# A change to a kernel

A Trainium2 kernel in Tile for eight cores. Each change is traced through the code before it is run; then its result is given, and at the end why.

## The inputs

From the reference program:

~~~python
D_MODEL = 1024
BATCH = 1
SEQ = 512
DEPTH = 2
CHUNK = 64
N_MIXERS = 4
N_A = len(range(0, DEPTH, N_MIXERS))
N_B = len(range(1, DEPTH, N_MIXERS))
N_C = len(range(2, DEPTH, N_MIXERS))
N_D = len(range(3, DEPTH, N_MIXERS))
EPS = 1e-6
Q_BLOCK = 128
MLA_HEADS = 16
MLA_NOPE = 64
MLA_ROPE = 32
MLA_QK = MLA_NOPE + MLA_ROPE
MLA_V = 64
MLA_Q_RANK = 384
MLA_KV_RANK = 256
ROPE_BASE = 10000.0
ML_HEADS = 4
ML_QK = D_MODEL // 8
ML_V = D_MODEL // 4
GATE_CAP = 15.0
GLA_HEADS = 4
GLA_K = D_MODEL // 8
GLA_V = D_MODEL // 4
GLA_GATE_RANK = 16
GLA_TAU = 16.0
CONV_WIDTH = 31
D_FF = 4 * D_MODEL
kernel_name = 'hybrid_streaming_encoder_block'
~~~

The reference program's inputs, by name, type and shape, before any split over the cores:

~~~text
x: bfloat16 [1, 512, 1024]
norm_mix: bfloat16 [2, 1024]
norm_ffn: bfloat16 [2, 1024]
mla_w_dq: bfloat16 [1, 1024, 384]
mla_q_norm: bfloat16 [1, 384]
mla_w_uq: bfloat16 [1, 384, 1536]
mla_w_dkv: bfloat16 [1, 1024, 288]
mla_kv_norm: bfloat16 [1, 256]
mla_w_ukv: bfloat16 [1, 256, 2048]
mla_q_gain: bfloat16 [1, 96]
mla_k_gain: bfloat16 [1, 96]
mla_w_o: bfloat16 [1, 1024, 1024]
mlstm_w_in: bfloat16 [1, 1024, 3072]
mlstm_w_if: bfloat16 [1, 1024, 8]
mlstm_b_if: bfloat16 [1, 8]
mlstm_head_norm: bfloat16 [1, 1024]
mlstm_w_o: bfloat16 [1, 1024, 1024]
gla_w_in: bfloat16 [0, 1024, 3072]
gla_w_a1: bfloat16 [0, 1024, 16]
gla_w_a2: bfloat16 [0, 16, 512]
gla_b_a: bfloat16 [0, 512]
gla_head_norm: bfloat16 [0, 1024]
gla_w_o: bfloat16 [0, 1024, 1024]
conv_w_pw1: bfloat16 [0, 1024, 2048]
conv_b_pw1: bfloat16 [0, 2048]
conv_w_dw: bfloat16 [0, 31, 1024]
conv_b_dw: bfloat16 [0, 1024]
conv_ln_g: bfloat16 [0, 1024]
conv_ln_b: bfloat16 [0, 1024]
conv_w_pw2: bfloat16 [0, 1024, 1024]
conv_b_pw2: bfloat16 [0, 1024]
ffn_w1: bfloat16 [2, 1024, 4096]
ffn_w2: bfloat16 [2, 4096, 1024]
~~~

## The kernel

This version passes the check below. Lines that stand in the diff are not repeated here, as marked.

~~~python
import numpy as np
import ml_dtypes
from concourse import mybir
import concourse.bass as bass
BF = mybir.dt.bfloat16
F16 = mybir.dt.float16
F32 = mybir.dt.float32
F32R = mybir.dt.float32r
ACT = mybir.ActivationFunctionType
ALU = mybir.AluOpType
AX = mybir.AxisListType
G8 = [list(range(8))]
ALL = ("core_a", "core_b", "hbm")
EPS = 1e-6
SYNC = mybir.DependencyInfo(mybir.DependencyClass.Sync, mybir.DependencyReason.DATA)
def input_shard_spec():
    return {
        "x": (None, ALL, None),
        "mla_w_uq": (None, None, ALL),
        "mla_w_ukv": (None, None, ALL),
        "ffn_w1": (None, None, ALL),
        "ffn_w2": (None, ALL, None),
    }
def _tables():
    half = 16
    inv = (10000.0 ** (-np.arange(half, dtype=np.float32) / np.float32(half))).astype(np.float32)
    ang = np.arange(512, dtype=np.float32)[:, None] * inv[None, :]
    cos, sin = np.cos(ang).T.astype(np.float32), np.sin(ang).T.astype(np.float32)
    cc = np.concatenate([cos, cos], 0)
    ss = np.concatenate([-sin, sin], 0)
# ... lines 31 to 41 stand in the diff
    c16[64:128, 0] = 1.0
    c16[0:64, 1, 0:64] = 1.0
    c16[64:128, 1, 64:128] = 1.0
    c16[64:96, 2] = 1.0
    pm = np.zeros((32, 160), np.float32)
    for c in range(96):
        pm[c % 32, c] = 1.0
# ... lines 49 to 55 stand in the diff
    qt_np, kt_np, sel_np, tri_np, c16_np, pm_np = _tables()
    qt_d = nc.inline_tensor(qt_np)
    kt_d = nc.inline_tensor(kt_np)
    sel_d = nc.inline_tensor(sel_np)
    f_d = nc.inline_tensor(np.concatenate([np.eye(128, dtype=np.float32), tri_np], 1))
    c16_d = nc.inline_tensor(c16_np)
    pm_d = nc.inline_tensor(pm_np)
    idb_d = nc.inline_tensor(np.eye(128).astype(ml_dtypes.bfloat16))
    with (
        tc.sbuf_pool(name="sb", bufs=1) as sb,
        tc.sbuf_pool(name="sc", bufs=1) as sc,
        tc.psum_pool(name="ps", bufs=7) as pp,
        tc.psum_pool(name="pw", bufs=1) as pw,
        tc.manual_schedule(engines={mybir.EngineType.PE}),
    ):
        def T(shape, dt, name):
            n = int(np.prod(shape[1:])) * (4 if dt in (F32, F32R) else 2)
            if name.startswith(KEEP) or n > 8192 or n <= 512:
                return sb.tile(shape, dt, name=name)
            if n > 2048:
                return sc.tile(shape, dt, name=name, tag="big", bufs=4)
            return sc.tile(shape, dt, name=name, tag="mid", bufs=20)
        def P(shape=(128, 512), dt=F32, name="b"):
            return pp.tile(list(shape), dt, name=name, tag="b")
        mm = nc.tensor.matmul
        V = nc.vector
        A = nc.scalar.activation
        def dma(o, i, after=None, eng=None):
            d = (eng or nc.sync).dma_start(out=o, in_=i)
            if after is not None:
                tc.add_manual_dep(d.ins, after.ins.name, SYNC, reason="load order")
            return d
        def kview(w):
            return w.rearrange("(k p) f -> p k f", p=128)
        x_sb = T([64, 1024], BF, "x_sb")
        dma(x_sb[:], ins["x"][0])
        gq = nc.gpsimd
        rowsA = T([16, 128], BF, "rowsA")
        dma(rowsA[:], ins["norm_mix"][:, :].rearrange("a (k f) -> (a k) f", f=128), eng=nc.scalar)
        idb = sb.tile([128, 128], BF, name="idb")
        dma(idb[:], idb_d[:, :])
        wdkv = T([128, 8, 288], BF, "wdkv")
        dma(wdkv[:], kview(ins["mla_w_dkv"][0]))
        wdq = T([128, 8, 384], BF, "wdq")
        dma(wdq[:], kview(ins["mla_w_dq"][0]))
        sm = T([1, 232], BF, "sm")
        dma(sm[:, 0:96], ins["mla_q_gain"][0:1, :], eng=gq)
        dma(sm[:, 112:208], ins["mla_k_gain"][0:1, :], eng=gq)
        rowsB = T([37, 128], BF, "rowsB")
        V.memset(rowsB[:], 0.0)
        dma(rowsB[32:35], ins["mla_q_norm"][0].rearrange("(k f) -> k f", f=128), eng=gq)
        dma(rowsB[35:37], ins["mla_kv_norm"][0].rearrange("(k f) -> k f", f=128), eng=gq)
        dma(rowsB[0:16], ins["norm_ffn"][:, :].rearrange("a (k f) -> (a k) f", f=128), eng=gq)
        dma(sm[:, 224:232], ins["mlstm_b_if"][0:1, :], eng=gq)
        pm = T([32, 160], F32, "pm")
        dma(pm[:], pm_d[:, :])
        pid = nc.sync.partition_id()
        head = nc.s_assert_within(pid >> 1, 0, 3, skip_runtime_bounds_check_because="the core index is below 8")
        ktab = T([64, 2, 64], F32, "ktab")
        dma(ktab[:], kt_d[bass.ds(pid, 1)].rearrange("o p c f -> (o p) c f"))
        sm2 = T([1, 128], BF, "sm2")
        dma(sm2[:], ins["mlstm_head_norm"][0:1, bass.ds(pid * 128, 128)])
        c16s = T([128, 3, 128], F16, "c16s")
        dma(c16s[:], c16_d[:, :, :])
        wukv = T([128, 2, 256], BF, "wukv")
        dma(wukv[:], kview(ins["mla_w_ukv"][0]))
        wuq = T([128, 3, 192], BF, "wuq")
        dma(wuq[:], kview(ins["mla_w_uq"][0]))
# ... lines 124 to 139 stand in the diff
        wrm = sb.tile([128, 512], BF, name="wrm")
        V.memset(wrm[:], 0.0)
        eps = T([128, 1], F32, "eps")
# ... lines 143 to 148 stand in the diff
        V.memset(msk[0:1, 1, 0:64], -1e30)
        ones_f = sb.tile([128, 512], F32, name="ones_f")
        nc.gpsimd.memset(ones_f[:], 1.0)
        wps = pw.tile([128, 512], F32, name="wps")
        def warm(n):
            for _ in range(n):
                mm(wps[:], ones_b[:], wrm[:], start=True, stop=True)
        def gb(c, n=64):
            return c.unsqueeze(2).to_broadcast([128, c.shape[1], n])
        def bm(t, n):
            return t.unsqueeze(1).to_broadcast([t.shape[0], n, t.shape[1]])
        def rstd_from(ms, out_t, n, scale):
            A(out_t, ms, ACT.Ln, bias=eps[0:n], scale=scale)
            A(out_t, out_t, ACT.Exp, scale=-0.5)
        def coll(outs_, n=1):
            return tc.collective(replica_groups=G8, shared_outs=outs_, sems=n)
        def bc(cc, s, o, i, pat, gather):
# ... lines 166 to 188 stand in the diff
            nc.tensor.transpose(xtp[:, k, :], x_sb[:, k * 128:(k + 1) * 128], idb[0:64, 0:64])
        xT = T([128, 8, 64], F32, "xT")
        V.tensor_copy(xT[:], xtp[:])
        colp = P((128, 16), BF)
        nc.tensor.transpose(colp[:], rowsA[:], idb[0:16, 0:16])
# ... lines 194 to 207 stand in the diff
        wuv = wuq[:].rearrange("p k (h c) -> p k h c", h=2)
        wkvv = wukv[:].rearrange("p k (h c) -> p k h c", h=2)
        wkn = T([128, 2, 2, 64], BF, "wkn")
        warm(8)
        krp0 = P((32, 64))
        for k in range(8):
            mm(krp0[:], wdkv[:, k, 256:288], hn0[:, k, :], start=k == 0, stop=k == 7)
        krs0 = T([32, 64], F32, "krs0")
        V.tensor_copy(krs0[:], krp0[:])
        dn = P((128, 5, 64))
        for m in (3, 4, 0, 1, 2):
            for k in range(8):
                w = wdq[:, k, m * 128:(m + 1) * 128] if m < 3 else wdkv[:, k, (m - 3) * 128:(m - 2) * 128]
                mm(dn[:, m, :], w, hn0[:, k, :], start=k == 0, stop=k == 7)
            if m == 4:
                krp = P((96, 2, 64))
                mm(krp[:, 0, :], pm[:, 0:96], krs0[:], start=True, stop=True)
                mm(krp[0:64, 1, :], pm[:, 96:160], krs0[:], start=True, stop=True)
                for r, o, a, n in ((0, 0, 64, 32), (0, 32, 80, 32), (0, 64, 0, 64), (1, 0, 176, 32), (1, 32, 176, 32),
                                   (1, 64, 112, 64), (2, 0, 192, 32), (2, 32, 192, 32), (3, 0, 224, 8)):
                    mm(scp[o:o + n, r:r + 1], sm[:, a:a + n], ones_b[0:1, 0:1], start=True, stop=True, tile_position=(0, o))
                mm(scp[:, 4:5], sm2[:], ones_b[0:1, 0:1], start=True, stop=True)
                colq = P((128, 37), BF)
                nc.tensor.transpose(colq[:], rowsB[:], idb[0:37, 0:37])
                col = T([128, 37], F32, "col")
                V.tensor_copy(col[:], colq[:])
                g_ffn = [col[:, 0:8], col[:, 8:16]]
        V.tensor_copy(sc_[0:64, 0:3], scp[0:64, 0:3])
        V.tensor_copy(sc_[64:128, 0:2], scp[64:128, 0:2])
        V.tensor_copy(sc_[0:8, 3:4], scp[0:8, 3:4])
        V.tensor_copy(sc_[:, 4:5], scp[:, 4:5])
        qgk = T([128, 1], F32, "qgk")
        V.tensor_copy(qgk[0:64], sc_[0:64, 0:1])
        V.tensor_tensor(qgk[64:128], sc_[64:128, 0:1], sc_[64:128, 1:2], ALU.mult)
        ktg = T([64, 2, 64], F32, "ktg")
        V.tensor_scalar(ktg[:, 0], ktab[:, 0], sc_[0:64, 1:2], None, ALU.mult)
        V.tensor_scalar(ktg[:, 1], ktab[:, 1], sc_[0:64, 2:3], None, ALU.mult)
        pay = T([128, 6, 64], F16, "pay")
        V.memset(pay[96:128, 5, :], 0.0)
        k1 = T([64, 64], F32, "k1")
        k2 = T([64, 64], F32, "k2")
        V.tensor_tensor(k1[:], krp[0:64, 0], ktg[:, 0], ALU.mult)
        V.tensor_tensor(k2[:], krp[0:64, 1], ktg[:, 1], ALU.mult)
        V.tensor_tensor(pay[0:64, 5], k1[:], k2[:], ALU.add)
        A(pay[64:96, 5], krp[64:96, 0], ACT.Square, scale=0.125)
        GA = T([128, 6, 512], F16, "GA")
        GAv = GA[:].rearrange("p c (r f) -> p c r f", r=8)
        with coll([GA[:]]) as cc:
            dsq = T([128, 5, 64], BF, "dsq")
            A(dsq[:], dn[:], ACT.Square)
            dms = P((128, 2, 64))
            for m in range(2):
                mm(dms[:, 1, :], ones_b[:], dsq[:, 3 + m, :], start=m == 0, stop=m == 1)
            for m in range(3):
                mm(dms[:, 0, :], ones_b[:], dsq[:, m, :], start=m == 0, stop=m == 2)
            drs = T([128, 2, 64], F32, "drs")
            A(drs[:, 0], dms[:, 0], ACT.Ln, bias=eps[:], scale=1.0 / 384)
            A(drs[:, 1], dms[:, 1], ACT.Ln, bias=eps[:], scale=1.0 / 256)
            A(drs[:], drs[:], ACT.Exp, scale=-0.5)
            dng = T([128, 5, 64], F32, "dng")
            V.tensor_tensor(dng[:], dn[:], gb(col[:, 32:37]), ALU.mult)
            V.tensor_tensor(pay[:, 0:3], dng[:, 0:3], bm(drs[:, 0], 3), ALU.mult)
            V.tensor_tensor(pay[:, 3:5], dng[:, 3:5], bm(drs[:, 1], 2), ALU.mult)
            inc = bc(cc, 0, GAv, pay[:], "R p c f -> S p c R f", True)
            cc.wait_inc(cc.sems[0], inc, acquire=[GA[:]])
        for o, a, n in ((64, 0, 64), (0, 64, 32), (32, 80, 16), (48, 64, 16)):
            V.tensor_copy(wq[:, :, :, o:o + n], wuv[:, :, :, a:a + n])
        V.tensor_copy(wkn[:], wkvv[:, :, :, 0:64])
        qtg = T([128, 512], F32, "qtg")
        V.tensor_scalar(qtg[:], qtab[:], qgk[:], None, ALU.mult)
        vt = T([128, 4, 2, 128], F16, "vt")
        nc.gpsimd.memset(vt[:, :, 0, 64:128], 1.0)
        nc.gpsimd.memset(vt[:, :, 1, 0:64], 1.0)
        warm(12)
        knp = P()
# ... lines 283 to 315 stand in the diff
        A(krs[:], kln[:], ACT.Exp, scale=-0.5)
# ... lines 317 to 338 stand in the diff
            mm(st[:, j * 128:(j + 1) * 128], msk[:, 0, :], msk[:, 1, :], start=False, stop=False)
            for i in range(j, 4):
                mm(st[:, i * 128:(i + 1) * 128], nms[h][:, i:i + 1].to_broadcast([128, 128]), idb[:], start=False, stop=i == 3)
            pt = T([128, 512], BF, f"pt{h}{j}")
            A(pt[:, j * 128:512], st[:, j * 128:512], ACT.Exp)
# ... lines 344 to 447 stand in the diff
                if m not in ys:
                    ys[m] = P()
                for k in ks:
                    mm(ys[m][:], w2s[i][:, k, m * 128:(m + 1) * 128], us[:, k, :], start=k == 0, stop=k == 3)
                if 3 in ks:
                    if m % 2:
                        A(part[:, m, :], ys[m][:], ACT.Copy)
                    else:
                        V.tensor_copy(part[:, m, :], ys[m][:])
            def y_send(pc):
                inc = bc(cc, pc, recv[:, pc], part[:, 2 * pc:2 * pc + 2, :].rearrange("p m (s f) -> p m s f", s=8), "R p m S f -> S p R m f", False)
                cc.wait_inc(cc.sems[pc], inc, acquire=[recv[:, pc]])
            def y_piece(pc):
                y_mm(2 * pc, range(4))
                y_mm(2 * pc + 1, range(4))
                y_send(pc)
            def s_piece(pc):
                acc = P((128, 2, 64))
                for r in range(8):
                    mm(acc[:], idb[:], recv[:, pc, r], start=r == 0, stop=r == 7)
                done(pc, acc, cc)
            for m in range(3):
                y_mm(m, range(3))
            for m in range(2):
                y_mm(m, (3,))
            y_send(0)
            y_mm(2, (3,))
            y_mm(3, range(4))
            y_send(1)
            y_piece(2)
# ... lines 478 to 640 stand in the diff
        rstd_from(st_[:], st_[:], 128, 1.0 / 256)
        un = T([128, 8, 64], F16, "un")
# ... lines 643 to 651 stand in the diff
        pend = []
        def done1(pc, acc, cc):
            s = slice(2 * pc, 2 * pc + 2)
            tmp = T([128, 2, 64], F32, f"tmp{pc}")
            V.tensor_tensor(tmp[:], acc[:], bm(r2[:], 2), ALU.mult)
            V.tensor_tensor(xb[:, s], tmp[:], x3[:, s], ALU.add)
            if pc:
                f_send(pc - 1, cc)
            if pc == 3:
                f_send(3, cc)
        def f_send(pc, cc):
            fp = P((64, 2, 128), BF)
            for m in range(2):
                nc.tensor.transpose(fp[:, m, :], xb[:, 2 * pc + m, :], idb[:])
# ... lines 666 to 672 stand in the diff
~~~

## The check

Each version is built for the chip and then run in the instruction-level simulator with its race detector on. The run must end, and the outputs must be finite and agree with the reference within bounds. A version can fail by a data race, a semaphore race, a deadlock, NaN or inf, wrong values, a read of memory that it has not written, or a refusal by the build. The simulator fills memory that was never written with NaN and refuses most reads of bytes that still belong to an earlier tile. Tile gives a tile its slot at its first write; tiles of one tag take their slots in the order in which the code first writes them, while other ready work may be reordered; a deadlock over slots is found when the kernel is built. The race detector takes semaphore waits and drains, with what follows from them, as order. Queue order serves between TensorE's matmuls and transposes, except in the row-tile case below; on another engine it does not order a compute instruction's write after an earlier compute instruction's read, whatever the distance. It also counts as data races, when nothing orders them, two engines on one PSUM bank and 32-partition quadrant, reads included; two matmuls from different row tiles of one tiling mode into one bank and quadrant; and two Pool instructions in which different Q7 cores both read or both write the same 16 partitions, the cores being counted from each operand's start partition. A wait on an engine's compute instruction covers its earlier compute instructions. Most reads of SBUF or PSUM bytes last written under another tensor's name are refused, padding included.

## Change 1, to the kernel above

~~~diff
--- before.py
+++ after.py
@@ -31,11 +31,13 @@
     qt = np.concatenate([cc, ss, np.ones((64, 512), np.float32)], 0) * np.float32(96.0 ** -0.5)
     kt = np.stack([np.concatenate([cc, cc], 0), np.concatenate([ss, ss], 0)], 1)
     kt = kt.reshape(64, 2, 8, 64).transpose(2, 0, 1, 3)
-    sel = np.zeros((4, 64, 2, 128), np.float32)
+    sel = np.zeros((4, 64, 3, 128), np.float32)
     for h in range(4):
         for g in range(2):
             sel[h, 4 * g + h, g] = 1.0
             sel[h, 32 + 4 * g + h, g] = 1.0
+        sel[h, 0, 2] = 1.0
+        sel[h, 32, 2] = 1.0
     tri = np.where(np.arange(128)[None, :] < np.arange(128)[:, None], 1e30, 0.0).astype(np.float32)
     c16 = np.zeros((128, 3, 128), np.float16)
     c16[0:32, 0] = 1.0
@@ -49,7 +51,7 @@
     for c in range(64):
         pm[(c + 16) % 32, 96 + c] = 1.0
     return np.ascontiguousarray(qt), np.ascontiguousarray(kt), sel.astype(np.float16), tri, c16, pm
-KEEP = ("x_sb", "wdq", "wdkv", "wuq", "wukv", "wq", "wkn", "wo0", "wo1", "w1_", "w2_", "win", "qtab", "qtg", "ones", "x1", "x2", "x3", "sm", "rows", "xT", "vt", "xof", "fo")
+KEEP = ("mG", "gG", "x_sb", "wdq", "wdkv", "wuq", "wukv", "wq", "wkn", "wo0", "wo1", "w1_", "w2_", "win", "qtab", "qtg", "ones", "x1", "x2", "x3", "sm", "rows", "xT", "vt", "xof", "fo")
 def kernel(tc, ins, outs):
     nc = tc.nc
     out = outs[0]
@@ -124,16 +126,15 @@
         qtab = T([128, 512], F32, "qtab")
         dma(qtab[:], qt_d[:, :])
         wo0 = T([128, 8, 1024], BF, "wo0")
-        wo1 = T([128, 8, 1024], BF, "wo1")
-        w1s = [T([128, 8, 512], BF, f"w1_{i}") for i in range(2)]
+        wo1 = wo0
+        w1s = [T([128, 8, 512], BF, "w1_")] * 2
         w2s = [T([128, 4, 1024], BF, f"w2_{i}") for i in range(2)]
         win = T([128, 4, 8, 128], BF, "win")
         wif = T([128, 8, 8], BF, "wif")
-        sel = T([64, 2, 128], F16, "sel")
+        sel = T([64, 3, 128], F16, "sel")
         fcon = T([128, 256], F32, "fcon")
         idf, tri = fcon[:, 0:128], fcon[:, 128:256]
         dma(wif[:], kview(ins["mlstm_w_if"][0]))
-        dma(w1s[0][:], kview(ins["ffn_w1"][0]))
         nc.scalar.preload_act_table_set("natural_log_exp_and_others")
         ones_b = sb.tile([128, 128], BF, name="ones_b")
         V.memset(ones_b[:], 1.0)
@@ -143,6 +144,10 @@
         V.memset(eps[:], EPS)
         one1 = T([128, 1], F32, "one1")
         V.memset(one1[:], 1.0)
+        ln256 = T([128, 1], F32, "ln256")
+        V.memset(ln256[:], float(np.log(256.0)))
+        m15 = T([128, 1], F32, "m15")
+        V.memset(m15[:], -15.0)
         msk = T([128, 2, 128], BF, "msk")
         V.memset(msk[:], 0.0)
         V.memset(msk[0:1, 0, 64:128], 1.0)
@@ -166,23 +171,29 @@
             kw = {"repeat": pat} if gather else {"rearrange": pat}
             return cc.remote_dma_broadcast_einops(o, i, remote_sem=cc.sems[s], **kw)
         class RowNorm:
-            def __init__(self, xf, g, tag):
-                self.xf, self.g, self.tag = xf, g, tag
+            def __init__(self, xf, tag):
+                self.xf, self.tag = xf, tag
                 self.sq = T([128, 8, 64], BF, "sq" + tag)
-                self.xg = T([128, 8, 64], F32, "xg" + tag)
                 self.ms = None
             def square(self, a, b):
                 A(self.sq[:, a:b], self.xf[:, a:b], ACT.Square)
-                V.tensor_tensor(self.xg[:, a:b], self.xf[:, a:b], gb(self.g[:, a:b]), ALU.mult)
             def sums(self, a, b):
                 if self.ms is None:
-                    self.ms = P((128, 64))
+                    self.bank = P()
+                    self.ms = self.bank[:, 0:64]
                 for k in range(a, b):
-                    mm(self.ms[:], ones_b[:], self.sq[:, k, :], start=k == 0, stop=k == 7)
-            def rstd(self):
-                rs = T([128, 64], F32, "rs" + self.tag)
-                rstd_from(self.ms[:], rs[:], 128, 1.0 / 1024)
-                return rs
+                    mm(self.ms, ones_b[:], self.sq[:, k, :], start=k == 0, stop=k == 7)
+            def logms(self):
+                lm = T([128, 64], F32, "lm" + self.tag)
+                A(lm[:], self.ms, ACT.Ln, bias=eps[:], scale=1.0 / 1024)
+                return lm
+        def scaled_gain(g, lm, tag):
+            c = T([128, 64], F32, "c" + tag)
+            nc.gpsimd.tensor_scalar(c[:], lm[:], 0.0, -0.5, ALU.max, ALU.mult)
+            A(c[:], c[:], ACT.Exp)
+            gc = T([128, 8, 64], F32, "gc" + tag)
+            nc.gpsimd.tensor_tensor(gc[:], gb(g), bm(c[:], 8), ALU.mult)
+            return gc
         warm(6)
         xtp = P((128, 8, 64), BF)
         for k in range(8):
@@ -194,14 +205,19 @@
         colA = T([128, 16], F32, "colA")
         V.tensor_copy(colA[:], colp[:])
         g_mix = [colA[:, 0:8], colA[:, 8:16]]
-        rn = RowNorm(xT, g_mix[0], "0")
+        rn = RowNorm(xT, "0")
         rn.square(0, 8)
+        xg0 = T([128, 8, 64], F32, "xg0")
+        V.tensor_tensor(xg0[:], xT[:], gb(g_mix[0]), ALU.mult)
         rn.sums(0, 8)
-        rs0 = rn.rstd()
+        lm0 = rn.logms()
+        rs0 = T([128, 64], F32, "rs0")
+        A(rs0[:], lm0[:], ACT.Exp, scale=-0.5)
         hn0 = T([128, 8, 64], F16, "hn0")
-        V.tensor_tensor(hn0[:], rn.xg[:], bm(rs0[:], 8), ALU.mult)
-        V.tensor_copy(sm[:, 96:112], sm[:, 64:80])
-        V.tensor_copy(sm[:, 208:224], sm[:, 176:192])
+        i_hn = V.tensor_tensor(hn0[:], xg0[:], bm(rs0[:], 8), ALU.mult)
+        for o, a in ((96, 64), (208, 176)):
+            d = V.tensor_copy(sm[:, o:o + 16], sm[:, a:a + 16])
+            tc.add_manual_dep(d.ins, i_hn.ins.name, SYNC, reason="order")
         scp = P((128, 5))
         sc_ = T([128, 5], F32, "sc_")
         wq = T([128, 3, 2, 128], BF, "wq")
@@ -283,33 +299,24 @@
         for k in range(2):
             i_kn = mm(knp[:], wkn[:, k].rearrange("p h c -> p (h c)"), GA[:, 3 + k, :], start=k == 0, stop=k == 1)
         dma(wo0[:], kview(ins["mla_w_o"][0]), after=i_kn)
-        dma(w2s[0][:], kview(ins["ffn_w2"][0]), after=i_kn)
+        dma(w1s[0][:], kview(ins["ffn_w1"][0]), after=i_kn)
         ksq = T([128, 512], F16, "ksq")
         A(ksq[:], knp[:], ACT.Square, scale=0.125)
-        qps, qns, qTs = [], [], []
-        def qproj(h):
+        qns, qsqs, qTs = [], [], []
+        for h in range(2):
             qp = P()
             for k in range(3):
                 mm(qp[:], wq[:, k, h, :], GA[:, k, :], start=k == 0, stop=k == 2)
-            qps.append(qp)
             qsq = T([128, 512], F16, f"qsq{h}")
             A(qsq[:], qp[:], ACT.Square, scale=0.125)
-            qn = T([128, 512], F32, f"qn{h}")
+            qsqs.append(qsq)
+            qn = T([128, 512], F32R, f"qn{h}")
             V.tensor_tensor(qn[:], qp[:], qtg[:], ALU.mult)
             qns.append(qn)
-            return qsq
-        def qnorm(h, qsq):
-            qms = P()
-            mm(qms[:], c16s[:, 0, :], qsq[:], start=True, stop=True)
-            qrs = T([128, 512], F32, f"qrs{h}")
-            rstd_from(qms[:], qrs[:], 128, 64.0 / 96)
-            qT = T([128, 512], F32R, f"qT{h}")
-            qTs.append(qT)
-            return lambda: V.tensor_tensor(qT[:], qns[h][:], qrs[:], ALU.mult)
-        qsq0 = qproj(0)
-        kms = P()
-        mm(kms[:], c16s[:, 2, :], GA[:, 5, :], start=True, stop=False)
-        mm(kms[:], c16s[:, 1, :], ksq[:], start=False, stop=True)
+            if h == 0:
+                kms = P()
+                mm(kms[:], c16s[:, 2, :], GA[:, 5, :], start=True, stop=False)
+                mm(kms[:], c16s[:, 1, :], ksq[:], start=False, stop=True)
         kln = T([128, 512], F32, "kln")
         A(kln[:], kms[:], ACT.Ln, bias=eps[:], scale=64.0 / 96)
         krs = T([128, 512], F32, "krs")
@@ -317,22 +324,41 @@
         kTs = [T([128, 512], F32R, f"kT{h}") for h in range(2)]
         V.tensor_tensor(kTs[0][64:128], knp[0:64], krs[0:64], ALU.mult)
         V.tensor_tensor(kTs[0][0:64], GA[0:64, 5, :], krs[0:64], ALU.mult)
-        q0 = qnorm(0, qsq0)
-        q0()
-        qsq1 = qproj(1)
         krx = T([64, 512], F32, "krx")
-        A(krx[:], kln[64:128], ACT.Exp, scale=-0.5)
+        nc.gpsimd.tensor_copy(krx[:], krs[64:128])
+        nc.gpsimd.tensor_tensor(kTs[1][0:64], GA[0:64, 5, :], krx[:], ALU.mult)
+        qms = P()
+        mm(qms[:], c16s[:, 0, :], qsqs[0][:], start=True, stop=True)
+        qcp = P((128, 8))
+        for h in range(2):
+            for i in range(4):
+                mm(qcp[:, 4 * h + i:4 * h + i + 1], qsqs[h][:, i * 128:(i + 1) * 128], c16s[:, 0, 0:1], start=True, stop=True)
+        vp = P((128, 4, 128))
+        for b in range(4):
+            for k in range(2):
+                mm(vp[:, b, :], GA[:, 3 + k, b * 128:(b + 1) * 128], wkvv[:, k, :, 64:128], start=k == 0, stop=k == 1)
+        qrs = [T([128, 512], F32, f"qrs{h}") for h in range(2)]
+        qrc = T([128, 8], F32, "qrc")
+        A(qrs[0][:], qms[:], ACT.Ln, bias=eps[:], scale=64.0 / 96)
+        A(qrc[:], qcp[:], ACT.Ln, bias=eps[:], scale=64.0 / 96)
+        A(qrs[0][:], qrs[0][:], ACT.Exp, scale=-0.5)
+        A(qrc[:], qrc[:], ACT.Exp, scale=-0.5)
         V.tensor_tensor(kTs[1][64:128], knp[64:128], krs[64:128], ALU.mult)
-        nc.gpsimd.tensor_tensor(kTs[1][0:64], GA[0:64, 5, :], krx[:], ALU.mult)
-        q1 = qnorm(1, qsq1)
+        nmr = [T([128, 4], F32, f"nmr{h}") for h in range(2)]
         nms = [T([128, 4], BF, f"nm{h}") for h in range(2)]
         pts = [[None] * 4, [None] * 4]
-        def s_max(h, i):
-            s = P()
-            n = (i + 1) * 128
-            mm(s[:, 0:n], qTs[h][:, i * 128:n], kTs[h][:, 0:n], start=True, stop=False)
-            mm(s[:, i * 128:n], msk[:, 1, :], msk[:, 0, :], start=False, stop=True)
-            V.tensor_reduce(nms[h][:, i:i + 1], s[:, 0:n], AX.X, ALU.max, negate=True)
+        def s_max(h):
+            for i in range(4):
+                s = P()
+                n = (i + 1) * 128
+                mm(s[:, 0:n], qns[h][:, i * 128:n], kTs[h][:, 0:n], start=True, stop=False)
+                mm(s[:, i * 128:n], msk[:, 1, :], msk[:, 0, :], start=False, stop=True)
+                V.tensor_reduce(nmr[h][:, i:i + 1], s[:, 0:n], AX.X, ALU.max, negate=True)
+            V.tensor_tensor(nms[h][:], nmr[h][:], qrc[:, 4 * h:4 * h + 4], ALU.mult)
+        def q_norm(h):
+            qT = T([128, 512], F32R, f"qT{h}")
+            qTs.append(qT)
+            V.tensor_tensor(qT[:], qns[h][:], qrs[h][:], ALU.mult)
         def s_exp(h, j):
             st = P()
             mm(st[:, j * 128:512], kTs[h][:, j * 128:(j + 1) * 128], qTs[h][:, j * 128:512], start=True, stop=False)
@@ -344,104 +370,97 @@
             pts[h][j] = pt
         oT = T([128, 512], F16, "oT")
         ops = [None, None]
-        def pv(h, js):
+        def pv(h, a, b, js):
             if ops[h] is None:
                 ops[h] = P()
-            for j in js:
-                mm(ops[h][:, j * 128:512], vt[:, j, h, :], pts[h][j][:, j * 128:512], start=j == 0, stop=j == 3)
-        def o_out(h):
+            for n, j in enumerate(js):
+                c = max(a, j * 128)
+                mm(ops[h][:, c:b], vt[:, j, h, :], pts[h][j][:, c:b], start=n == 0, stop=n == len(js) - 1)
+        def o_out(h, a, b):
             op = ops[h]
             so, sd = slice(64 * h, 64 * h + 64), slice(64 - 64 * h, 128 - 64 * h)
-            rc = T([128, 512], F32, f"rc{h}")
-            A(rc[so], op[sd], ACT.Ln)
-            A(rc[so], rc[so], ACT.Exp, scale=-1.0)
-            V.tensor_tensor(oT[so], op[so], rc[so], ALU.mult)
-        for i in (3, 2, 1, 0):
-            s_max(0, i)
-        q1()
-        vp = P((128, 4, 128))
-        for b in range(4):
-            for k in range(2):
-                mm(vp[:, b, :], GA[:, 3 + k, b * 128:(b + 1) * 128], wkvv[:, k, :, 64:128], start=k == 0, stop=k == 1)
+            rc = T([128, 512], F32, f"rc{h}{a}")
+            A(rc[so, a:b], op[sd, a:b], ACT.Ln)
+            A(rc[so, a:b], rc[so, a:b], ACT.Exp, scale=-1.0)
+            V.tensor_tensor(oT[so, a:b], op[so, a:b], rc[so, a:b], ALU.mult)
+        q_norm(0)
+        s_max(0)
+        qms1 = P()
+        mm(qms1[:], c16s[:, 0, :], qsqs[1][:], start=True, stop=True)
+        A(qrs[1][:], qms1[:], ACT.Ln, bias=eps[:], scale=64.0 / 96)
+        A(qrs[1][:], qrs[1][:], ACT.Exp, scale=-0.5)
         A(vt[:, :, 0, 0:64], vp[:, :, 0:64], ACT.Copy)
         A(vt[:, :, 1, 64:128], vp[:, :, 64:128], ACT.Copy)
         s_exp(0, 0)
         s_exp(0, 1)
-        s_max(1, 3)
-        s_max(1, 2)
+        s_max(1)
+        q_norm(1)
         s_exp(0, 2)
-        s_max(1, 1)
         s_exp(0, 3)
-        s_max(1, 0)
-        pv(0, (0, 1, 2, 3))
+        pv(0, 0, 512, (0, 1, 2, 3))
         s_exp(1, 0)
         s_exp(1, 1)
-        o_out(0)
-        s_exp(1, 2)
-        s_exp(1, 3)
+        o_out(0, 0, 512)
         oG = T([128, 8, 64], F16, "oG")
         with coll([oG[:]]) as cc:
-            pv(1, (0, 1, 2, 3))
-            o_out(1)
+            pv(1, 0, 256, (0, 1))
+            s_exp(1, 2)
+            s_exp(1, 3)
+            o_out(1, 0, 256)
+            pv(1, 256, 512, (0, 1, 2, 3))
+            o_out(1, 256, 512)
             inc = bc(cc, 0, oG[:], oT[:].rearrange("p (s f) -> p s f", s=8), "R p S f -> S p R f", False)
             cc.wait_inc(cc.sems[0], inc, acquire=[oG[:]])
         warm(12)
-        def out_proj(wo, rhs, xres, tag, norm):
-            y = P((128, 8, 64))
-            xn = T([128, 8, 64], F32, "x" + tag)
-            norm.xf = xn
-            last = None
-            for half in range(2):
-                a, b = 4 * half, 4 * half + 4
-                for m in range(a, b):
-                    for k in range(8):
-                        last = mm(y[:, m, :], wo[:, k, m * 128:(m + 1) * 128], rhs[:, k, :], start=k == 0, stop=k == 7)
-                V.tensor_tensor(xn[:, a:b], y[:, a:b], xres[:, a:b], ALU.add)
-                norm.square(a, b)
-                if half:
-                    norm.sums(0, 4)
-            warm(2)
-            norm.sums(4, 8)
-            return xn, last
-        def ffn_in(i, xres, wo, rhs, dt):
+        def ffn_in(i, xres, wo, rhs, dt, gc):
             tag = f"f{i}"
             hG = T([128, 8, 512], dt, "hG" + tag)
             hGv = hG[:].rearrange("p c (r f) -> p c r f", r=8)
             hn = T([128, 8, 64], dt, "hn" + tag)
-            norm = RowNorm(None, g_ffn[i], tag)
-            with coll([hG[:]], 2) as cc:
-                xn, last = out_proj(wo, rhs, xres, f"{2 * i + 1}", norm)
-                rs = norm.rstd()
-                for p in range(2):
-                    s = slice(4 * p, 4 * p + 4)
-                    if i == 0:
-                        V.tensor_tensor(hn[:, s], norm.xg[:, s], bm(rs[:], 4), ALU.mult)
-                    else:
-                        V.tensor_copy(hn[:, s], norm.xg[:, s])
-                    inc = bc(cc, p, hGv[:, s], hn[:, s], "R p c f -> S p c R f", True)
-                for p in range(2):
-                    cc.wait_inc(cc.sems[p], inc, acquire=[hG[:, 4 * p:4 * p + 4]])
-            return xn, rs, hG
-        def ffn(i, hG, dt, done):
+            xn = T([128, 8, 64], F32, f"x{2 * i + 1}")
+            norm = RowNorm(xn, tag)
+            ya = [P((128, 4, 64)) for _ in range(2)]
+            with coll([hG[:]], 4) as cc:
+                for pc in range(4):
+                    s = slice(2 * pc, 2 * pc + 2)
+                    y = ya[pc % 2]
+                    yo = 2 * (pc // 2)
+                    for m in (0, 1):
+                        for k in range(8):
+                            mm(y[:, yo + m, :], wo[:, k, (2 * pc + m) * 128:(2 * pc + m + 1) * 128], rhs[:, k, :], start=k == 0, stop=k == 7)
+                    V.tensor_tensor(xn[:, s], y[:, yo:yo + 2], xres[:, s], ALU.add)
+                    V.tensor_tensor(hn[:, s], xn[:, s], gc[:, s], ALU.mult)
+                    inc = bc(cc, pc, hGv[:, s], hn[:, s], "R p c f -> S p c R f", True)
+                    norm.square(2 * pc, 2 * pc + 2)
+                for pc in range(4):
+                    cc.wait_inc(cc.sems[pc], inc, acquire=[hG[:, 2 * pc:2 * pc + 2]])
+                norm.sums(0, 8)
+            return xn, norm.logms(), hG
+        def ffn(i, hG, dt, done, between):
             tag = f"f{i}"
-            warm(10)
+            warm(2)
             us = T([128, 4, 512], dt, "u" + tag)
             hs = [P() for _ in range(4)]
             for m in range(4):
-                for k in range(4):
+                for k in range(2):
                     last = mm(hs[m][:], w1s[i][:, k, m * 128:(m + 1) * 128], hG[:, k, :], start=k == 0, stop=False)
-            if i == 0:
-                later_loads(last)
+                if m == 0:
+                    dma(w2s[i][:], kview(ins["ffn_w2"][i]), after=last)
+                    if i == 0:
+                        later_loads(last)
+            for m in range(4):
+                for k in range(2, 4):
+                    mm(hs[m][:], w1s[i][:, k, m * 128:(m + 1) * 128], hG[:, k, :], start=False, stop=False)
             for m in range(4):
                 for k in range(4, 8):
                     mm(hs[m][:], w1s[i][:, k, m * 128:(m + 1) * 128], hG[:, k, :], start=False, stop=k == 7)
                 r = T([128, 512], F32, f"r{tag}{m}")
                 V.tensor_scalar(r[:], hs[m][:], 0.0, None, ALU.max)
-                A(us[:, m, :], r[:], ACT.Square)
+                A(us[:, m, :], r[:], ACT.Square, scale=0.0625)
             part = T([128, 8, 512], BF, "part" + tag)
             recv = T([128, 4, 8, 2, 64], BF, "recv" + tag)
             accs = {}
-            ctx = coll([recv[:]] if i == 0 else [recv[:], fG[:]], 4 if i == 0 else 8)
+            ctx = coll([recv[:], mG[:], gG[:]] if i == 0 else [recv[:], fG[:]], 9 if i == 0 else 8)
             cc = ctx.__enter__()
             ys = {}
             def y_mm(m, ks):
@@ -478,163 +497,178 @@
             s_piece(0)
             y_piece(3)
             s_piece(1)
-            warm(2)
             s_piece(2)
-            warm(5)
+            between()
             s_piece(3)
-            return ctx
+            return ctx, cc
         def later_loads(last):
             wi = ins["mlstm_w_in"][0]
             for j, off in enumerate((head * 128, head * 128 + 512, pid * 128 + 1024, pid * 128 + 2048)):
                 dma(win[:, j], kview(wi[:, bass.ds(off, 128)]), after=last if j == 0 else None)
             dma(sel[:], sel_d[bass.ds(head, 1)].rearrange("o p c f -> (o p) c f"))
             dma(fcon[:], f_d[:, :])
-            dma(w1s[1][:], kview(ins["ffn_w1"][1]))
-        x1, rs1, hG0 = ffn_in(0, xT, wo0, oG, F16)
+        gc0 = scaled_gain(g_ffn[0], lm0, "0")
+        x1, lm1, hG0 = ffn_in(0, xT, wo0, oG, F16, gc0)
+        r1 = T([128, 64], F32, "r1")
+        V.scalar_tensor_tensor(r1[:], lm0[:], 0.0, lm1[:], ALU.max, ALU.subtract)
+        A(r1[:], r1[:], ACT.Exp, bias=ln256[:])
+        gc1 = scaled_gain(g_mix[1], lm1, "1")
         x2 = T([128, 8, 64], F32, "x2")
-        mnorm = RowNorm(x2, g_mix[1], "m")
+        mnorm = RowNorm(x2, "m")
+        mG = T([128, 8, 512], F16, "mG")
+        mGv = mG[:].rearrange("p c (r f) -> p c r f", r=8)
+        gG = T([64, 3, 8, 64], F16, "gG")
+        hn1 = T([128, 8, 64], F16, "hn1")
         def done0(pc, acc, cc):
             s = slice(2 * pc, 2 * pc + 2)
-            V.tensor_tensor(x2[:, s], acc[:], x1[:, s], ALU.add)
+            tmp = T([128, 2, 64], F32, f"tma{pc}")
+            V.tensor_tensor(tmp[:], acc[:], bm(r1[:], 2), ALU.mult)
+            V.tensor_tensor(x2[:, s], tmp[:], x1[:, s], ALU.add)
+            V.tensor_tensor(hn1[:, s], x2[:, s], gc1[:, s], ALU.mult)
+            inc = bc(cc, 4 + pc, mGv[:, s], hn1[:, s], "R p c f -> S p c R f", True)
+            cc.wait_inc(cc.sems[4 + pc], inc, acquire=[mG[:, s]])
             mnorm.square(2 * pc, 2 * pc + 2)
-            if pc >= 2:
-                mnorm.sums(2 * pc - 4, 2 * pc - 2)
-        ctx = ffn(0, hG0, F16, done0)
-        ctx.__exit__(None, None, None)
-        mG = T([128, 8, 512], F16, "mG")
-        mGv = mG[:].rearrange("p c (r f) -> p c r f", r=8)
-        gG = T([64, 8, 2, 64], F16, "gG")
-        hn1 = T([128, 8, 64], F16, "hn1")
-        with coll([mG[:], gG[:]], 3) as cc:
-            mnorm.sums(4, 6)
-            warm(2)
-            mnorm.sums(6, 8)
-            rsm = mnorm.rstd()
-            for p in range(2):
-                s = slice(4 * p, 4 * p + 4)
-                V.tensor_tensor(hn1[:, s], mnorm.xg[:, s], bm(rsm[:], 4), ALU.mult)
-                inc = bc(cc, p, mGv[:, s], hn1[:, s], "R p c f -> S p c R f", True)
-            warm(3)
-            gp = P((8, 64))
-            for k in range(8):
-                mm(gp[:], wif[:, k, :], hn1[:, k, :], start=k == 0, stop=k == 7)
-            b2 = T([8, 1], F32, "b2")
-            V.tensor_scalar(b2[:], sc_[0:8, 3:4], 2.0 / 15, None, ALU.mult)
-            ge = T([8, 64], F32, "ge")
-            A(ge[:], gp[:], ACT.Exp, bias=b2[:], scale=2.0 / 15)
-            V.tensor_scalar(ge[:], ge[:], 1.0, None, ALU.add)
-            gr = T([8, 64], F32, "gr")
-            V.reciprocal(gr[:], ge[:])
-            gv = T([8, 2, 64], F32, "gv")
-            V.tensor_scalar(gv[:, 0], gr[:], -30.0, 15.0, ALU.mult, ALU.add)
-            A(gv[:, 1], gv[:, 0], ACT.Exp, scale=-1.0)
-            A(gv[:, 1], gv[:, 1], ACT.Ln, bias=one1[0:8])
-            gpay = T([64, 2, 64], F16, "gpay")
-            nc.gpsimd.memset(gpay[:], 0.0)
-            V.tensor_copy(gpay[0:8], gv[:])
-            V.tensor_tensor(gpay[32:40], gv[:], gpay[0:8], ALU.subtract)
-            inc2 = bc(cc, 2, gG[:].rearrange("p r c f -> p r (c f)"), gpay[:].rearrange("p c f -> p (c f)"), "R p f -> S p R f", True)
-            for p in range(2):
-                cc.wait_inc(cc.sems[p], inc, acquire=[mG[:, 4 * p:4 * p + 4]])
-            cc.wait_inc(cc.sems[2], inc2, acquire=[gG[:]])
-        warm(8)
         prj = {}
         def proj(j, ks):
+            if j not in prj:
+                prj[j] = P()
             for k in ks:
                 r = mm(prj[j][:], win[:, j, k, :], mG[:, k, :], start=k == 0, stop=k == 7)
             return r
-        prj = {0: P(), 1: P()}
-        proj(0, range(4))
-        i_pj = proj(1, range(4))
+        def between0():
+            for j in (0, 1):
+                proj(j, range(4))
+        ctx, cc = ffn(0, hG0, F16, done0, between0)
+        for j in (0, 1):
+            proj(j, range(4, 6))
+        mnorm.sums(0, 8)
+        gp = mnorm.bank[0:8, 64:128]
+        for k in range(8):
+            mm(gp, wif[:, k, :], hn1[:, k, :], start=k == 0, stop=k == 7)
+        lm2 = mnorm.logms()
+        gv = T([8, 3, 64], F32, "gv")
+        V.scalar_tensor_tensor(gv[:, 2], lm1[0:8], 0.0, lm2[0:8], ALU.max, ALU.subtract)
+        fr = T([8, 64], F32, "fr")
+        A(fr[:], gv[:, 2], ACT.Exp, scale=0.5)
+        gz = T([8, 64], F32, "gz")
+        V.tensor_tensor(gz[:], gp, fr[:], ALU.mult)
+        b2 = T([8, 1], F32, "b2")
+        V.tensor_scalar(b2[:], sc_[0:8, 3:4], 2.0 / 15, None, ALU.mult)
+        ge = T([8, 64], F32, "ge")
+        A(ge[:], gz[:], ACT.Exp, bias=b2[:], scale=2.0 / 15)
+        V.tensor_scalar(ge[:], ge[:], 1e18, 1.0, ALU.min, ALU.add)
+        gr = T([8, 64], F32, "gr")
+        V.reciprocal(gr[:], ge[:])
+        A(gv[:, 1], gr[:], ACT.Exp, bias=m15[0:8], scale=30.0)
+        A(gv[:, 1], gv[:, 1], ACT.Ln, bias=one1[0:8])
+        V.tensor_scalar(gv[:, 0], gr[:], -30.0, 15.0, ALU.mult, ALU.add)
+        gpay = T([64, 3, 64], F16, "gpay")
+        nc.gpsimd.memset(gpay[:], 0.0)
+        V.tensor_copy(gpay[0:8], gv[:])
+        V.tensor_tensor(gpay[32:40], gv[:], gpay[0:8], ALU.subtract)
+        inc = bc(cc, 8, gG[:], gpay[:], "R p c f -> S p c R f", True)
+        cc.wait_inc(cc.sems[8], inc, acquire=[gG[:]])
+        ctx.__exit__(None, None, None)
+        for j in (0, 1):
+            i_pj = proj(j, range(6, 8))
         dma(wo1[:], kview(ins["mlstm_w_o"][0]), after=i_pj)
-        dma(w2s[1][:], kview(ins["ffn_w2"][1]), after=i_pj)
-        gip, gfp = P(), P()
-        mm(gfp[:], sel[:, 1, :], gG[:, :, 1, :], start=True, stop=True)
-        mm(gip[:], sel[:, 0, :], gG[:, :, 0, :], start=True, stop=True)
-        proj(0, range(4, 8))
-        proj(1, range(4, 8))
+        dma(w1s[1][:], kview(ins["ffn_w1"][1]), after=i_pj)
+        qk = []
+        for j in range(2):
+            t = T([128, 512], F16, f"qk{j}")
+            A(t[:], prj[j][:], ACT.Copy)
+            qk.append(t)
+        proj(3, range(8))
+        osb = T([128, 512], F32, "osb")
+        A(osb[:], prj[3][:], ACT.Copy)
+        mvp = P((128, 4, 128))
+        for b in range(4):
+            for k in range(8):
+                mm(mvp[:, b, :], mG[:, k, b * 128:(b + 1) * 128], win[:, 2, k, :], start=k == 0, stop=k == 7)
+        gfp, gip, glp = P(), P(), P()
+        mm(gfp[:], sel[:, 1, :], gG[:, 1, :, :], start=True, stop=True)
+        mm(gip[:], sel[:, 0, :], gG[:, 0, :, :], start=True, stop=True)
+        mm(glp[:], sel[:, 2, :], gG[:, 2, :, :], start=True, stop=True)
+        lcp = mnorm.bank[:, 128:132]
+        for b in range(4):
+            mm(lcp[:, b:b + 1], gG[:, 2, 2 * b:2 * b + 2, :], sel[:, 2, 0:1], start=True, stop=True)
+        lc = T([128, 4], F32, "lc")
+        A(lc[:], lcp, ACT.Copy, scale=0.5)
+        fc = T([128, 4], F32, "fc")
+        A(fc[:], lc[:], ACT.Exp)
+        ft = T([128, 512], F32, "ft")
+        A(ft[:], glp[:], ACT.Exp, scale=0.5)
+        of = T([128, 512], F32, "of")
+        nc.gpsimd.tensor_tensor(of[:], osb[:], ft[:], ALU.mult)
+        mv = T([128, 4, 128], F16, "mv")
+        for b in range(4):
+            A(mv[:, b], mvp[:, b], ACT.Copy, scale=fc[:, b:b + 1])
         bn = T([128, 512], F32, "bn")
         V.tensor_tensor_scan(bn[:], ones_f[:], gfp[:], 0.0, ALU.mult, ALU.add)
         av = T([128, 512], F32, "av")
         V.tensor_tensor(av[:], gip[:], bn[:], ALU.add)
         mx = T([128, 512], F32, "mx")
         V.tensor_tensor_scan(mx[:], av[:], av[:], 0.0, ALU.max, ALU.max)
-        as_ = T([128, 4], F32, "as_")
-        junk = T([128, 128], F32, "junk")
-        qk = []
-        for j in range(2):
-            t = T([128, 512], F16, f"qk{j}")
-            A(t[:], prj[j][:], ACT.Copy)
-            qk.append(t)
         ss = []
         for b in range(4):
             s = P()
             mm(s[:, b * 128:512], qk[1][:, b * 128:(b + 1) * 128], qk[0][:, b * 128:512], start=True, stop=True)
             ss.append(s)
-        prj[3] = P()
-        proj(3, range(8))
+        as_ = T([128, 4], F32, "as_")
+        junk = T([128, 128], F32, "junk")
         mxd = T([128, 4, 128], F32, "mxd")
-        V.tensor_tensor(mxd[:], mx[:].rearrange("p (j f) -> p j f", j=4), bm(tri, 4), ALU.add)
         es = []
         for j in range(4):
-            V.scalar_tensor_tensor(junk[:], av[:, j * 128:(j + 1) * 128], 1.0, idf, ALU.mult, ALU.mult, accum_out=as_[:, j:j + 1])
+            V.scalar_tensor_tensor(junk[:], av[:, j * 128:(j + 1) * 128], lc[:, j:j + 1], idf, ALU.add, ALU.mult, accum_out=as_[:, j:j + 1])
+            if j == 0:
+                V.tensor_tensor(mxd[:], mx[:].rearrange("p (j f) -> p j f", j=4), bm(tri, 4), ALU.add)
             e = T([128, 512], F32, f"e{j}")
             A(e[:, j * 128:(j + 1) * 128], mxd[:, j, :], ACT.Exp, bias=as_[:, j:j + 1], scale=-1.0)
             if j < 3:
                 A(e[:, (j + 1) * 128:512], mx[:, (j + 1) * 128:512], ACT.Exp, bias=as_[:, j:j + 1], scale=-1.0)
             es.append(e)
         emt = T([128, 512], F32, "emt")
-        nc.gpsimd.tensor_tensor(emt[:], bn[:], mx[:], ALU.subtract)
+        V.scalar_tensor_tensor(emt[:], glp[:], -0.5, bn[:], ALU.mult, ALU.add)
+        nc.gpsimd.tensor_tensor(emt[:], emt[:], mx[:], ALU.subtract)
         A(emt[:], emt[:], ACT.Exp)
         pjs = []
         for j in range(4):
             pj = T([128, 512], BF, f"pj{j}")
             V.scalar_tensor_tensor(pj[:, j * 128:512], ss[j][:, j * 128:512], 128.0 ** -0.5, es[j][:, j * 128:512], ALU.mult, ALU.mult)
             pjs.append(pj)
-        mvp = P((128, 4, 128))
-        mv = T([128, 4, 128], F16, "mv")
-        def vproj(b):
-            for k in range(8):
-                mm(mvp[:, b, :], mG[:, k, b * 128:(b + 1) * 128], win[:, 2, k, :], start=k == 0, stop=k == 7)
-        vproj(0)
-        vproj(1)
-        nump, denp = P(), P()
+        denp, nump = P(), P()
         for j in range(4):
             sl = slice(j * 128, 512)
             mm(denp[:, sl], ones_b[:], pjs[j][:, sl], start=j == 0, stop=j == 3)
-        dm = T([128, 512], F32, "dm")
-        A(dm[:], denp[:], ACT.Abs)
-        V.tensor_tensor(dm[:], dm[:], emt[:], ALU.max)
-        vproj(2)
-        vproj(3)
-        A(mv[:], mvp[:], ACT.Copy)
-        A(dm[:], dm[:], ACT.Ln)
-        A(dm[:], dm[:], ACT.Exp, scale=-1.0)
         for j in range(4):
             sl = slice(j * 128, 512)
             mm(nump[:, sl], mv[:, j, :], pjs[j][:, sl], start=j == 0, stop=j == 3)
         oe = T([128, 512], F32, "oe")
-        A(oe[:], prj[3][:], ACT.Exp, scale=-1.0)
-        V.tensor_scalar(oe[:], oe[:], 1e18, None, ALU.min)
+        A(oe[:], of[:], ACT.Exp, scale=-1.0)
+        nc.gpsimd.tensor_scalar(oe[:], oe[:], 1e18, None, ALU.min)
         A(oe[:], oe[:], ACT.Ln, bias=one1[:])
+        dm = T([128, 512], F32, "dm")
+        A(dm[:], denp[:], ACT.Abs)
+        V.tensor_tensor(dm[:], dm[:], emt[:], ALU.max)
         A(oe[:], oe[:], ACT.Exp, scale=-1.0)
+        A(dm[:], dm[:], ACT.Ln)
+        hsq = T([128, 512], BF, "hsq")
+        A(hsq[:], nump[:], ACT.Square)
+        A(dm[:], dm[:], ACT.Exp, scale=-1.0)
         doe = T([128, 512], F32, "doe")
         V.scalar_tensor_tensor(doe[:], oe[:], sc_[:, 4:5], dm[:], ALU.mult, ALU.mult)
         dm2 = T([128, 512], F32, "dm2")
         nc.gpsimd.tensor_tensor(dm2[:], dm[:], dm[:], ALU.mult)
-        hsq = T([128, 512], BF, "hsq")
-        A(hsq[:], nump[:], ACT.Square)
         up = T([128, 2, 512], BF, "up")
         ur = T([128, 8, 2, 64], BF, "ur")
         with coll([ur[:]]) as cc:
-            warm(2)
             hms = P()
             mm(hms[:], ones_b[:], hsq[:], start=True, stop=True)
             V.tensor_tensor(up[:, 0], nump[:], doe[:], ALU.mult)
             V.tensor_tensor(up[:, 1], hms[:], dm2[:], ALU.mult)
             inc = bc(cc, 0, ur[:], up[:].rearrange("p c (s f) -> p c s f", s=8), "R p c S f -> S p R c f", False)
             cc.wait_inc(cc.sems[0], inc, acquire=[ur[:]])
-        warm(10)
+        warm(8)
         st_ = T([128, 4, 64], F32, "st_")
         urv = ur[:].rearrange("p (h two) c f -> p h two c f", two=2)
         V.tensor_tensor(st_[:], urv[:, :, 0, 1, :], urv[:, :, 1, 1, :], ALU.add)
@@ -643,9 +677,11 @@
         unv = un[:].rearrange("p (h two) f -> p h two f", two=2)
         for w in range(2):
             V.tensor_tensor(unv[:, :, w, :], urv[:, :, w, 0, :], st_[:], ALU.mult)
-        x3, rs3, hG1 = ffn_in(1, x2, wo1, un, BF)
+        gc2 = T([128, 8, 64], F32, "gc2")
+        nc.gpsimd.tensor_copy(gc2[:], gb(g_ffn[1]))
+        x3, lm3, hG1 = ffn_in(1, x2, wo1, un, BF, gc2)
         r2 = T([128, 64], F32, "r2")
-        V.tensor_tensor(r2[:], rs3[:], rs3[:], ALU.mult)
+        A(r2[:], lm3[:], ACT.Exp, bias=ln256[:], scale=-1.0)
         fG = T([64, 4, 8, 256], BF, "fG")
         fo = T([64, 4, 256], BF, "fo")
         xb = T([128, 8, 64], BF, "xb")
@@ -666,7 +702,7 @@
             V.tensor_copy(fo[:, pc], fp[:].rearrange("p k f -> p (k f)"))
             inc = bc(cc, 4 + pc, fG[:, pc], fo[:, pc], "R p f -> S p R f", True)
             cc.wait_inc(cc.sems[4 + pc], inc, acquire=[fG[:, pc]])
-        ctx = ffn(1, hG1, BF, done1)
+        ctx, _ = ffn(1, hG1, BF, done1, lambda: warm(3))
         ctx.__exit__(None, None, None)
         for pc in range(4):
             dma(out[0, :, pc * 256:(pc + 1) * 256].rearrange("(r p) f -> p r f", p=64), fG[:, pc])
~~~

### Trace

1. Hunks in order.
   - `sel` gains a third plane (rows 0 and 32); KEEP gains `mG`, `gG`.
   - `wo1 = wo0`; one `w1_` tile serves both layers; the early w1 load is gone.
   - New constants `ln256`, `m15`.
   - RowNorm loses its gain and takes a full bank; `logms` and `scaled_gain` (Pool) are new.
   - `i_hn` gets two manual dependencies.
   - Attention: w1 load after `i_kn`, `krx` copied on Pool, `qcp` columns, maxima from unnormalised `qns`, `pv`/`o_out` by column range.
   - `ffn_in`: four pieces, 4 semaphores, banks `ya[0..1]`.
   - `ffn`: w2 loaded inside, square scaled by 0.0625, 9 semaphores for layer 0, a `between` hook.
   - The mG/gG gathers move into the layer-0 collective.
   - The mLSTM gets `glp`, `lcp`, `fc`, `ft`; the tail gets `gc2` and a new `r2`.

2. Shared weights. Does a second load overwrite a live weight? `dma(wo1[:], ..., after=i_pj)` writes the tile last read in `ffn_in(0)`; `i_pj` is `proj(1, range(6, 8))`, far later in PE program order, and it is the same tile, so the write-after-read is tracked too. `w1s[1]` follows on the same terms, after ffn 0's last `hs`. `w2s[i]` is written before `y_mm` reads it, and the two layers keep separate w2 tiles. Closed.

3. Algebra of layer 0. `c = exp(-0.5*max(lm0,0))`, so `hn = x1*g*c`, while the true factor is `exp(-0.5*lm1)`. Relu-square is of degree 2, so the correction is `exp(max(lm0,0)-lm1)`. `r1` is `max(lm0,0) - lm1`, exponentiated with bias `ln256`; the square of `0.0625*r` supplies the 1/256. These match. Layer 1: `gc2` is the plain gain and `r2 = exp(-lm3 + ln256)`, which matches.

4. mLSTM algebra. `gv[:, 2] = max(lm1,0) - lm2`, and half of it is the log factor f. Gate: `gz = gp*fr`. With `gr = 1/(e+1)`, `gv0 = 15-30gr` and `gv1 = ln(1+exp(30gr-15))`: the capped gate and its softplus of the negative. The key factor enters as `av + lc` in `as_`, the value factor as `scale=fc`. The query factor cancels from num/den once the floor is divided by it: `emt = exp(-0.5*glp + bn - mx)`. The o gate is `osb*ft`. For `lcp`, column b contracts 64 partitions of `gG[:, 2, 2b:2b+2, :]` (2x64 = 128 positions) with rows 0 and 32, the high and low halves. For b=0, 1, 3 the rank pairs are 0-1, 2-3, 6-7. `lm1` and `lm2` come from a matmul with `ones_b`, so every row holds the same sum and row 0 suffices.

5. Attention maxima. Per query `nmr = -max(qn.k)`, times `qrc > 0`. `qcp` column 4h+i is `qsqs[h]` block i contracted with column 0 of plane 0, the sum `qms` broadcasts. The -1e30 mask never covers a whole row. The shift cancels in num/den. Correct.

6. Split `pv(1)`. First call: j=0 over 0:256 (start), j=1 over 128:256 (stop). Second: j=0, 1, 2 over 256:512, j=3 over 384:512. Does the second start damage the first? By the Trainium skill's PSUM page, a first matmul clears bits over the bank, not data, and the first group is finished. `o_out(1, 0, 256)` reads that bank on ACT and DVE before the second group in code, and Tile serialises same-bank accesses by two engines. No conflict.

7. `mnorm.bank`: `ms` in columns 0:64, `gp` in 64:128 on partitions 0:8, `lcp` in 128:132. `gp` starts after the `ms` group ended; `logms` and `gz` read after; `lcp` comes after those reads. Every column read was written under the same tile. The `ya` banks likewise: piece 2 starts columns 2:4 of `ya[0]` after piece 0 ended, and the DVE read of piece 0 is serialised. Fine.

8. PSUM slots, 7 of tag `b`. Attention opening: knp, qp0, kms, qp1, qms, qcp, vp are seven. The first `s` needs one back: qp0 returns after `qsq0` and `qn0`, which need no later matmul. Tail: prj0, prj1, bank, prj3, mvp, gfp, gip are seven; glp takes prj0's slot after `qk0`. ss0 to ss3 can take prj1 (qk1), prj3 (osb), gfp (scan) and gip (`av`), with bank (`lc`) and mvp (`fc`, `mv`) also returning. `lc` needs `lcp`, which precedes `ss` in PE order. denp and nump fit. No cycle.

9. SBUF tags. `sel` is now 768 bytes, so it joins `mid` (20 slots). Around `emt` the live set is at most sel, fcon, two qk, osb, ft, of, mv, bn, av, mx, mxd, four e, emt: 17. Before pj3 needs a 21st slot, `sel` goes after `lcp`, osb and ft after `of`. `big` loses mG: GA, hG, u, part, then recv in GA's slot, whose readers are done. Growth in the one-slot pool (mG 8192, gG 3072) is below what wo1 and a w1 tile free (24576).

10. Collective. Does PE wait on data whose send comes later? `between0` reads mG chunks 0:4, pieces 0 and 1, sent in `done0(0)` and `done0(1)`, both from earlier `s_piece` calls. `proj(4, 6)` needs piece 2, `proj(6, 8)` piece 3. Each piece has its own semaphore, 4 to 7, and the gates 8: none is shared. In `ffn_in` the last `inc` is used for four equal pieces on four semaphores. No hang.

11. Pool operands. None is in PSUM: `c`, `gc`, `of`, `emt`, `oe`, `gc2` and `krx` all read SBUF. `krx` is the shifted one: it reads `krs[64:128]`, so cores 0-3 read partitions 64-127, where a full operand gives them to cores 4-7. Could a full Pool read stand unordered beside it? The products `gc` are `mid` tiles first written after the `rc` tiles, so after `kTs[1][0:64]`, which waits on `krx`. The `c` step may run early; then ACT's Exp of `c` waits for it, and should that Exp precede `krs` on ACT, the wait for `krs` covers it. If `c` instead follows the `kTs[1]` product, the wait stands in front. Closes on those orders.

12. Remaining operands. `emt` and `done0` take one PSUM input each. Copy with a `[128,1]` scale is an ordinary pointer scale. The `lcp` stationary has two contiguous free dims, 128 columns. The manual dependencies after `i_hn` point backward, so no cycle.

13. Forecast: no fault follows from the printed lines. The riskiest new access is the early `mG` read inside the layer-0 collective, closed by `cc.wait_inc(cc.sems[4 + pc], inc, acquire=[mG[:, s]])`. What doubt remains lies in the Pool copy and the new operand forms. A pass is expected.

Verdict before the run: it passes the check (chance of passing: 72 in 100).

### Result

The version passed the check.

## Why change 1 passed

A near version deadlocked:

~~~text
concourse.bass_interp.DeadlockException: Deadlock detected!
Tile partf0_757 (needed by I-774, InstTensorCopy from kernel.py::474) is waiting for a slot of tag 'big' of pool 'sc' (bufs=4); all of that tag's slots are held by gG_697, mG_696, recvf0_758, uf0_701.
If the tiles on a line above must be live at the same time, raise bufs= for their tag or give some of them another tag.
Core 0, ins I-777, InstRemoteDMABroadcastHostgenTriggerAnt from kernel.py::172 deadlocked waiting for instruction I-776, InstActivation from kernel.py::472 to complete in instruction I-777
[cut]
~~~

From that version to this one:

~~~diff
--- before.py
+++ after.py
@@ -52,5 +52,5 @@
         pm[(c + 16) % 32, 96 + c] = 1.0
     return np.ascontiguousarray(qt), np.ascontiguousarray(kt), sel.astype(np.float16), tri, c16, pm
-KEEP = ("x_sb", "wdq", "wdkv", "wuq", "wukv", "wq", "wkn", "wo0", "wo1", "w1_", "w2_", "win", "qtab", "qtg", "ones", "x1", "x2", "x3", "sm", "rows", "xT", "vt", "xof", "fo")
+KEEP = ("mG", "gG", "x_sb", "wdq", "wdkv", "wuq", "wukv", "wq", "wkn", "wo0", "wo1", "w1_", "w2_", "win", "qtab", "qtg", "ones", "x1", "x2", "x3", "sm", "rows", "xT", "vt", "xof", "fo")
 def kernel(tc, ins, outs):
     nc = tc.nc
@@ -127,5 +127,5 @@
         dma(qtab[:], qt_d[:, :])
         wo0 = T([128, 8, 1024], BF, "wo0")
-        wo1 = T([128, 8, 1024], BF, "wo1")
+        wo1 = wo0
         w1s = [T([128, 8, 512], BF, "w1_")] * 2
         w2s = [T([128, 4, 1024], BF, f"w2_{i}") for i in range(2)]
@@ -371,9 +371,10 @@
         oT = T([128, 512], F16, "oT")
         ops = [None, None]
-        def pv(h, js):
+        def pv(h, a, b, js):
             if ops[h] is None:
                 ops[h] = P()
-            for j in js:
-                mm(ops[h][:, j * 128:512], vt[:, j, h, :], pts[h][j][:, j * 128:512], start=j == 0, stop=j == 3)
+            for n, j in enumerate(js):
+                c = max(a, j * 128)
+                mm(ops[h][:, c:b], vt[:, j, h, :], pts[h][j][:, c:b], start=n == 0, stop=n == len(js) - 1)
         def o_out(h, a, b):
             op = ops[h]
@@ -397,5 +398,5 @@
         s_exp(0, 2)
         s_exp(0, 3)
-        pv(0, (0, 1, 2, 3))
+        pv(0, 0, 512, (0, 1, 2, 3))
         s_exp(1, 0)
         s_exp(1, 1)
@@ -403,9 +404,9 @@
         oG = T([128, 8, 64], F16, "oG")
         with coll([oG[:]]) as cc:
-            pv(1, (0, 1))
+            pv(1, 0, 256, (0, 1))
             s_exp(1, 2)
             s_exp(1, 3)
             o_out(1, 0, 256)
-            pv(1, (2, 3))
+            pv(1, 256, 512, (0, 1, 2, 3))
             o_out(1, 256, 512)
             inc = bc(cc, 0, oG[:], oT[:].rearrange("p (s f) -> p s f", s=8), "R p S f -> S p R f", False)
~~~

The place most easily broken is the four-slot tag `big` inside the layer-0 collective. The change opens that collective over `recv`, `mG` and `gG` together, while `us` and `part` are also needed. All of these exceed 2048 bytes without exceeding 8192, so by size alone `T` would send each to `tag="big", bufs=4`.

The line that keeps it right is the new `KEEP` tuple, which begins with `"mG", "gG"` and sends both tiles to the pool `sb`. Then `uf0`, `partf0` and `recvf0` fit in `big`.

The near version's message shows what that prevents: `partf0` waits for a slot of `big`, all four held by `gG`, `mG`, `recvf0` and `uf0`. The gathers into `mG` and `gG` need results computed from `part`, so those slots cannot come free first. The rule is in the code of `T` and in the message: tiles live at the same time need as many slots.

The same step also makes room in `sb`: `wo1 = wo0` removes a 16384-byte tile, against 8192 for `mG` and 3072 for `gG`. The `pv` hunks make each column range its own start/stop group; the message does not concern them.

On a chip. No chip run of this version is shown, and a pass in the simulator leaves that open.

The trace in hindsight. The forecast was right. Step 9 decided it: `big` loses mG to KEEP, and the growth in the one-slot pool is covered. It never asked what an unkept mG and gG would do, though it named the tiles and sizes correctly.

Step 10 says "from earlier `s_piece` calls" and "each piece has its own semaphore", both true.

Step 11 rests partly on a guess about early scheduling of `c`; the run reported no race, which settles that doubt for the checker only. Step 8's slot order and step 6's second `start` are also settled for the checker.

One detail of step 9 is shown false: it gives `part` a slot of `big` before `recv`. The message has `recvf0` holding a slot while `partf0` still waits, and the code that opens the collective before `part` is written is the same here, so `recv` comes first and `part` takes the slot that GA leaves. The count of live tiles, and with it the conclusion, is unchanged.

To carry over. When a change opens one collective over more destination buffers, count the tiles of each shared tag that must be live together against `bufs`, including where a name or size rule places each new buffer.
